# A change to a kernel

A Trainium2 kernel in Tile. Each change is traced through the code before it is run; then its result is given, and at the end why.

## The inputs

From the reference program:

~~~python
D_MODEL = 2048
BATCH = 1
SEQ = 512
DEPTH = 1
A_HEADS = 8
A_HEAD_DIM = 64
A_Q_RANK = 384
A_KV_RANK = 256
IDX_HEADS = 16
IDX_DIM = 64
DSA_TOPK = 256
DSA_Q_BLOCK = 128
SSM_GROUP = 16
SSM_GROUPS = 32
SSM_WIDTH = SSM_GROUP * SSM_GROUPS
SSM_STATE = 64
C_HEADS = 8
C_HEAD_DIM = 64
MOBA_BLOCK = 256
MOBA_TOPK = 3
MOBA_Q_BLOCK = 32
N_BRANCH = 3
BRANCH_WIDTH = 512
D_FF = 256 * math.ceil(8 * D_MODEL / 3 / 256)
CONV_WIDTH = 3
REL_BUCKETS = 32
REL_MAX_DIST = 128
LN_EPS = 1e-5
NEG_INF = -1e30
DEEPNORM_ALPHA = (2 * DEPTH) ** 0.25
DEEPNORM_BETA = (8 * DEPTH) ** -0.25
IN_SPLITS = (A_Q_RANK, A_KV_RANK, IDX_DIM, IDX_HEADS, SSM_WIDTH,
             C_HEADS * C_HEAD_DIM, C_HEADS * C_HEAD_DIM, C_HEADS * C_HEAD_DIM,
             N_BRANCH * D_MODEL)
IN_WIDTH = sum(IN_SPLITS)
kernel_name = 'dsa_s5_moba_gated_hybrid'
F32 = jnp.float32
_first_inputs = setup_inputs
_narrow_inputs = setup_inputs
~~~

The reference program's inputs, by name, type and shape:

~~~text
x: float32 [1, 512, 2048]
rel_bias: float32 [32, 16]
w_in: float32 [1, 2048, 8912]
cq_gain: float32 [1, 384]
ckv_gain: float32 [1, 256]
w_uq: float32 [1, 384, 8, 64]
w_uk: float32 [1, 256, 8, 64]
w_uv: float32 [1, 256, 8, 64]
w_qidx: float32 [1, 384, 16, 64]
lam_re: float32 [1, 32, 64]
lam_im: float32 [1, 32, 64]
log_step: float32 [1, 32]
b_re: float32 [1, 32, 64, 16]
b_im: float32 [1, 32, 64, 16]
c_re: float32 [1, 32, 16, 64]
c_im: float32 [1, 32, 16, 64]
d_skip: float32 [1, 512]
w_glu: float32 [1, 512, 512]
b_glu: float32 [1, 512]
w_branch: float32 [1, 3, 512, 2048]
w_out: float32 [1, 2048, 2048]
ln1_g: float32 [1, 2048]
ln1_b: float32 [1, 2048]
w_up: float32 [1, 2048, 11264]
conv_w: float32 [1, 3, 11264]
conv_b: float32 [1, 11264]
w_down: float32 [1, 5632, 2048]
ln2_g: float32 [1, 2048]
ln2_b: float32 [1, 2048]
~~~

## The kernel

This version passes the check below. Parts that the changes do not touch are left out, as marked.

~~~python
import math
from contextlib import ExitStack
import concourse.bass as bass
import concourse.tile as tile
from concourse import mybir
from concourse.masks import make_identity
from concourse._compat import with_exitstack
F32 = mybir.dt.float32
F32R = mybir.dt.float32r
BF16 = mybir.dt.bfloat16
AF = mybir.ActivationFunctionType
ALU = mybir.AluOpType
AX = mybir.AxisListType
PSUM = bass.MemoryType.PSUM
DRAM = bass.MemoryType.DRAM
RIGHT = "right"
P = 128
T = 512
NT = 4
D = 2048
KD = 16
DFF = 5632
NF = 44
ALPHA = 2.0 ** 0.25
EPS = 1e-5
BIG = 1e30
HP = 2000
WK = 11
SEQ = [0, 0, 1, 3, 3, 3, 3, 3, 0, 0, 1, 1, 1, 1, 1, 1]
AHEAD = [(n, d2) for d2 in range(8) for n in range(3)][-sum(SEQ):]
C_CQ, C_U, C_QC, C_KC, C_VC, C_G = 0, 720, 1232, 1744, 2256, 2768
@with_exitstack
def tile_trunk(ctx: ExitStack, tc: tile.TileContext, x, rel_bias, w_in, cq_gain, ckv_gain,
               w_uq, w_uk, w_uv, w_qidx, lam_re, lam_im, log_step, b_re, b_im, c_re, c_im,
               d_skip, w_glu, b_glu, w_branch, w_out, ln1_g, ln1_b, w_up, conv_w, conv_b,
               w_down, ln2_g, ln2_b, onehot, out):
    nc = tc.nc
    cp = ctx.enter_context(tc.tile_pool(name="cp", bufs=1))
    xp = ctx.enter_context(tc.tile_pool(name="xp", bufs=32))
    ring = ctx.enter_context(tc.tile_pool(name="ring", bufs=2))
    tx = ctx.enter_context(ExitStack())
    thp = tx.enter_context(tc.tile_pool(name="thp", bufs=2))
    ps = ctx.enter_context(tc.tile_pool(name="ps", bufs=1, space=PSUM))
    dr = ctx.enter_context(tc.tile_pool(name="dr", bufs=1, space=DRAM))
    def mm_bank():
        return ps.tile([P, 512], F32, tag="mm", name="mmb", bufs=4)
    def at_bank():
        return ps.tile([P, 512], F32, tag="at", name="atb", bufs=3)
    tp_bank = at_bank
    def av_bank():
        return ps.tile([P, 512], F32, tag="av", name="avb", bufs=1)
    def load_raw(w2, k0, nk, c0, n):
        raw = ring.tile([P, nk, n], F32, tag="raw", name="raw", bufs=3)
        nc.sync.dma_start(raw, w2[k0 * P:(k0 + nk) * P, c0:c0 + n].rearrange("(k p) n -> p k n", p=P))
        return raw
    def split_w(wh, wl, raw):
        with tc.high_priority(HP):
            nc.scalar.activation(wh, raw, AF.Copy)
            nc.vector.tensor_sub(wl, raw, wh.bitcast(F32))
    def wunit(w2, k0, nk, c0, n):
        raw = load_raw(w2, k0, nk, c0, n)
        wh = ring.tile([P, nk, n], F32R, tag="wh", name="wh")
        wl = ring.tile([P, nk, n], F32R, tag="wl", name="wl")
        split_w(wh, wl, raw)
        return wh, wl
    def split(dst_h, dst_l, src, scale=1.0):
        nc.scalar.activation(dst_h, src, AF.Copy, scale=scale)
        if scale == 1.0:
            nc.vector.tensor_sub(dst_l, src, dst_h.bitcast(F32))
        else:
            nc.vector.scalar_tensor_tensor(dst_l, src, scale, dst_h.bitcast(F32),
                                           op0=ALU.mult, op1=ALU.subtract)
    def mm3(o, ah, al, bh, bl, start, stop):
        nc.tensor.matmul(o, ah, bh, start=start, stop=False)
        nc.tensor.matmul(o, ah, bl, start=False, stop=False)
        nc.tensor.matmul(o, al, bh, start=False, stop=stop)
    def gemm_w(w2, cols, xs, kq=4):
        nk = len(xs)
# ... lines 79 to 91 left out
    def pair_unit(src, k0, nk, p):
        raw = ring.tile([P, nk, 2, P], F32, tag="raw", name="raw", bufs=3)
        for a in range(2):
            nc.sync.dma_start(raw[:, :, a], src[:, k0:k0 + nk, a, p * P:(p + 1) * P])
        wh = ring.tile([P, nk, 2, P], F32R, tag="wh", name="wh")
        wl = ring.tile([P, nk, 2, P], F32R, tag="wl", name="wl")
        split_w(wh, wl, raw)
        return wh, wl
    def gemm_pair(src, p, xs=None):
        xs = xs or xT
        banks = mm_bank(), mm_bank()
        for k0 in range(0, KD, 4):
            wh, wl = pair_unit(src, k0, 4, p)
            for a in range(2):
                for k in range(4):
                    kk = k0 + k
                    mm3(banks[a], wh[:, k, a], wl[:, k, a], xs[kk][0], xs[kk][1], kk == 0, kk == KD - 1)
        return banks
    ident = cp.tile([P, P], F32, name="ident")
    make_identity(nc, ident)
    identb = cp.tile([P, P], BF16, name="identb")
    nc.vector.tensor_copy(identb, ident)
    halfn = cp.tile([P, 4], F32, name="halfn")
    nc.gpsimd.memset(halfn, -0.5)
    mside = ctx.enter_context(ExitStack())
    def right(stack, name, bufs=1):
        with tc.using_default_side(RIGHT):
            return stack.enter_context(tc.tile_pool(name=name, bufs=bufs, reuse_waits="tile"))
    osp = right(mside, "osp")
    ds = right(mside, "ds")
    def s5_pow_e(pool, y, name):
        sh = list(y.shape)
        n_ = [0]
        def tl(dt=F32):
            n_[0] += 1
            return pool.tile(sh, dt, tag=f"pe{n_[0]}", name=f"pe{n_[0]}")
        v = nc.vector
# ... lines 129 to 142 left out
    s5 = mside.enter_context(ExitStack())
    sp = right(s5, "sp")
    lhsB = sp.tile([96, 4, 2, 4, P], F32R, name="lhsB")
    lbd = dr.tile([3, P, 2, 512], F32, name="lbd")
    ctr = sp.tile([P, 4, P], F32, name="ctr")
    cti = sp.tile([P, 4, P], F32, name="cti")
    ebc = sp.tile([P, 16, 32], F32, name="ebc")
    ebs = sp.tile([P, 16, 32], F32, name="ebs")
    cs = sp.tile([P, 9, 16], F32, name="cs")
    sn = sp.tile([P, 9, 16], F32, name="sn")
    er = sp.tile([P, 16], F32, name="er")
    def s5_params():
        v = nc.vector
        pp = tmp.enter_context(tc.tile_pool(name="s5p", bufs=1))
        rows_ = []
        for nm, src in (("lr", lam_re), ("li", lam_im)):
            r = pp.tile([16, P], F32, name="r" + nm)
            nc.scalar.dma_start(r, src[0].rearrange("(q g) n -> q (g n)", g=2))
            rows_.append(r)
        ls = pp.tile([16, 2], F32, name="ls")
        nc.scalar.dma_start(ls, log_step[0].rearrange("(q g) -> q g", g=2))
        lsr = pp.tile([16, P], F32, name="lsr")
# ... lines 165 to 169 left out
        lam = pp.tile([P, 48], F32, name="lam")
        v.tensor_copy(lam, tb[:, 0:48])
        lr, li, lg = lam[:, 0:16], lam[:, 16:32], lam[:, 32:48]
        st = s5_pow_e(pp, lg, "st")
        a = pp.tile([P, 16], F32, name="a")
        v.tensor_mul(a, lr, st)
        th = pp.tile([P, 9, 16], F32, name="th")
        v.tensor_mul(th[:, 0], li, st)
        e_ = s5_pow_e(pp, a, "ea")
        v.tensor_copy(er, e_)
# ... lines 180 to 184 left out
        k = pp.tile([P, 9, 16], F32, name="kk")
        u = pp.tile([P, 9, 16], F32, name="uu")
        z = pp.tile([P, 9, 16], F32, name="zz")
        S = pp.tile([P, 9, 16], F32, name="SS")
        C = pp.tile([P, 9, 16], F32, name="CC")
# ... lines 190 to 206 left out
        cm1 = pp.tile([P, 9, 16], F32, name="cm1")
        v.scalar_tensor_tensor(cm1, S, -2.0, S, op0=ALU.mult, op1=ALU.mult)
        v.tensor_scalar(cs, cm1, 1.0, None, op0=ALU.add)
        nr = pp.tile([P, 16], F32, name="nr")
        ni = pp.tile([P, 16], F32, name="ni")
        t0 = pp.tile([P, 16], F32, name="t0")
        den = pp.tile([P, 16], F32, name="den")
        cr = pp.tile([P, 16], F32, name="cr")
        ci = pp.tile([P, 16], F32, name="ci")
# ... lines 216 to 231 left out
        B = []
        for nm, src in (("br", b_re), ("bi", b_im)):
            b = pp.tile([P, 16, 16], F32, name=nm)
# ... lines 235 to 238 left out
        m0 = pp.tile([P, 16, 16], F32, name="m0")
        m1 = pp.tile([P, 16, 16], F32, name="m1")
        for c, (i0, i1, op) in enumerate(((0, 1, ALU.subtract), (1, 0, ALU.add))):
            bm = pp.tile([P, 16, 2, 16], F32, tag="bm", name="bm", bufs=2)
# ... lines 243 to 253 left out
            bh = pp.tile([P, 4, P], F32R, tag="bh", name="bh")
            bl = pp.tile([P, 4, P], F32R, tag="bl", name="bl")
# ... lines 256 to 258 left out
        for c, (src, dst, sg) in enumerate(((c_re, ctr, 1.0), (c_im, cti, -1.0))):
            tb = tp_bank()
            cd = xin.tile([P, 4, 2, 64], F32, tag="xi", name="cd")
            for h in range(2):
                nc.scalar.dma_start(cd[:, :, h], src[0].rearrange("(q g) p n -> (g p) q n", q=4))
            for G in range(4):
                nc.tensor.transpose(tb[:, G * P:(G + 1) * P], cd[:, G].rearrange("p a n -> p (a n)"), ident)
            nc.vector.memset(dst, 0.0)
            for g in range(2):
                hf = slice(64 * g, 64 * g + 64)
                sel = lambda t_: t_[hf].rearrange("p (q g c) -> p q g c", g=2, c=16)[:, :, g, :]
                v.tensor_scalar(sel(dst.rearrange("p q c -> p (q c)")), sel(tb), sg, None, op0=ALU.mult)
        v.memset(ebc[:, :, 0:1], 1.0)
        v.memset(ebs[:, :, 0:1], 0.0)
        ta = pp.tile([P, 16, 16], F32, name="ta")
        tb_ = pp.tile([P, 16, 16], F32, name="tb_")
        for k in range(5):
            L = 1 << k
# ... lines 277 to 289 left out
    xin = tmp.enter_context(tc.tile_pool(name="xin", bufs=8))
    for kq in range(4):
        xi = []
        for t in range(NT):
            xt = xin.tile([P, 512], F32, tag="xi", name="xi")
            nc.sync.dma_start(xt, x2[t * P:(t + 1) * P, kq * 512:(kq + 1) * 512])
            xi.append(xt)
        for k in range(4):
# ... lines 298 to 300 left out
            h = xp.tile([P, T], F32R, tag="x", name="xh")
            l = xp.tile([P, T], F32R, tag="x", name="xl")
# ... lines 303 to 306 left out
            next(s5_gen)
    def columns(pool, name, row_ap, nrow, dst=None):
        r = pool.tile([nrow, P], F32, name="r_" + name)
        nc.scalar.dma_start(r, row_ap)
        tb = tp_bank()
        nc.tensor.transpose(tb[:, :nrow], r, ident[:nrow, :nrow])
        c = (dst or cp).tile([P, nrow], F32, name="c_" + name)
        nc.vector.tensor_copy(c, tb[:, :nrow])
        return c
    rows = lambda v, n: v[0].rearrange("(r p) -> r p", p=P)
    rwp = tmp.enter_context(tc.tile_pool(name="rwp", bufs=1))
    cqg = columns(rwp, "cqg", rows(cq_gain, 3), 3)
    ckvg = columns(rwp, "ckvg", rows(ckv_gain, 2), 2)
    dsk = columns(rwp, "dsk", rows(d_skip, 4), 4)
    bglu = columns(rwp, "bglu", rows(b_glu, 4), 4)
    nc.vector.tensor_scalar(bglu, bglu, 0.5, None, op0=ALU.mult)
    fdr = dr.tile([16, 23, 640], F32, name="fdr")
    def t5_rows():
        with tc.using_default_side(RIGHT), tc.tile_pool(name="t5", bufs=1, reuse_waits="tile") as t5:
            oh = t5.tile([32, 640], F32, name="oh")
            nc.sync.dma_start(oh, onehot)
            rb = t5.tile([32, 16], F32, name="rb")
            nc.sync.dma_start(rb, rel_bias)
            fr = t5.tile([16, 640], F32, name="fr")
            tb = tp_bank()
            nc.tensor.matmul(tb[:16, :512], rb, oh[:, 0:512], start=True, stop=True)
            nc.vector.tensor_copy(fr[:, 0:512], tb[:16, :512])
            nc.vector.memset(fr[:, 512:640], BIG)
            nc.sync.dma_start(fdr, fr[:, None, :].to_broadcast([16, 23, 640]))
    mx = ctx.enter_context(ExitStack())
    def w2k(name, w=512, dt=F32):
        return wk.tile([P, w], dt, tag="w", name=name)
    def q_stacks(bank, scale):
        sa = qp.tile([P, T], F32R, tag="q", name="sa")
        sb = qp.tile([P, T], F32R, tag="q", name="sb")
        nc.scalar.activation(sa[0:64], bank[0:64], AF.Copy, scale=scale)
        nc.vector.scalar_tensor_tensor(sa[64:128], bank[0:64], scale, sa[0:64].bitcast(F32),
                                       op0=ALU.mult, op1=ALU.subtract)
        nc.scalar.activation(sb[64:128], bank[64:128], AF.Copy, scale=scale)
        nc.vector.scalar_tensor_tensor(sb[0:64], bank[64:128], scale, sb[64:128].bitcast(F32),
                                       op0=ALU.mult, op1=ALU.subtract)
        return sa, sb
    def k_stacks(bank):
        ka = qp.tile([P, T], F32R, tag="q", name="ka")
        kb = qp.tile([P, T], F32R, tag="q", name="kb")
        la = qp.tile([P, T], F32R, tag="q", name="la")
        lb = qp.tile([P, T], F32R, tag="q", name="lb")
        nc.scalar.activation(ka[0:64], bank[0:64], AF.Copy)
        nc.scalar.activation(kb[64:128], bank[64:128], AF.Copy)
        nc.vector.tensor_sub(la[0:64], bank[0:64], ka[0:64].bitcast(F32))
        nc.vector.tensor_sub(lb[64:128], bank[64:128], kb[64:128].bitcast(F32))
# ... lines 358 to 362 left out
    def v_store(bank, t):
        src = bank.rearrange("p (a c d) -> p a c d", a=2, c=2)
        nc.scalar.activation(vh[:, t, :, 0::2, :], src, AF.Copy)
        nc.vector.tensor_sub(vl[:, t, :, 0::2, :], src, vh[:, t, :, 0::2, :].bitcast(F32))
    POFF = (0, 128, 384, 768)
    def logits(head, hd, qs, kst, mask):
        s, kk, kl = qs[hd], kst[0][hd], kst[1][hd]
        strip = w2k("strip")
        f = fdr[head]
        nc.gpsimd.dma_start(strip, bass.AP(tensor=f.tensor, offset=f.offset + 127,
                                           ap=[[640 - 16, 8], [640 - 1, 16], [1, 512]]))
        pt = vp.tile([P, 1280], F32, tag="pt", name="pt", bufs=2)
        mn = cp.tile([P, NT], F32, tag="mn", name="mn", bufs=3)
        sm = cp.tile([P, NT], F32, tag="sm", name="sm", bufs=3)
        rs = cp.tile([P, NT], F32, tag="rs", name="rs", bufs=3)
        for i in range(NT):
            W = P * (i + 1)
            lb = at_bank()
            qi = slice(i * P, (i + 1) * P)
            nc.tensor.matmul(lb[:, :W], s[:, qi], kk[:, :W], start=True, stop=False)
            mk = mask is not None and i > 0
            nc.tensor.matmul(lb[:, :W], s[:, qi], kl[:, :W], start=False, stop=not mk)
            if mk:
                nc.tensor.matmul(lb[:, :W], identb, mask[i], start=False, stop=True)
            p_ = pt[:, POFF[i]:POFF[i] + W]
            nc.vector.tensor_tensor_reduce(p_, lb[:, :W], strip[:, 384 - i * P:384 - i * P + W],
                                           1.0, 3e38, ALU.add, ALU.min, mn[:, i:i + 1])
            nc.scalar.activation(p_, p_, AF.Exp, bias=mn[:, i:i + 1], scale=-1.0,
                                 accum_out=sm[:, i:i + 1])
        nc.vector.reciprocal(rs, sm)
        for i in range(NT):
            p_ = pt[:, POFF[i]:POFF[i] + P * (i + 1)]
            nc.vector.tensor_scalar(p_, p_, rs[:, i:i + 1], None, op0=ALU.mult)
        return pt
    def values(pr, hd, pt, avb):
# ... lines 398 to 411 left out
    def o_tile(n, c):
        pool = osp if n == 1 else op_
        oT[n, c] = pool.tile([P, T], F32, name=f"o{n}{c}")
        return oT[n, c]
    uT = [None] * 4
    ysp = [None] * 4
    def s5_u(g):
        for pr, bank in enumerate(gemm_w(w_in2, (C_U + 256 * g, C_U + 256 * g + 256), xT)):
            nc.scalar.activation(o_tile(1, 2 * g + pr), bank, AF.Copy)
    def u_split(G):
        h, l = w2k("uh", dt=F32R), w2k("ul", dt=F32R)
        split(h, l, oT[1, G])
        us = [qp.tile([P, T], F32R, tag="q", name="us") for _ in range(4)]
        for q in range(4):
            for j, t_ in enumerate((h, l, h)):
                nc.sync.dma_start(us[q][32 * j:32 * j + 32].bitcast(F32), t_[32 * q:32 * q + 32].bitcast(F32))
        return us
    def s5_tile(G):
# ... lines 430 to 433 left out
        for q in range(4):
            pr = 4 * G + q
            rw = slice(32 * q, 32 * q + 32)
            ec, es = w2k("ec"), w2k("es")
            s.activation(ec[:, 0:32], ebc[:, pr], AF.Copy)
            s.activation(es[:, 0:32], ebs[:, pr], AF.Copy)
            ta = w2k("ta")
            for k in range(5, 9):
                L = 1 << k
                ck, sk = cs[:, k, pr:pr + 1], sn[:, k, pr:pr + 1]
                s.activation(ta[:, 0:L], es[:, 0:L], AF.Copy, scale=sk)
                s.activation(ta[:, L:2 * L], ec[:, 0:L], AF.Copy, scale=sk)
                v.scalar_tensor_tensor(ec[:, L:2 * L], ec[:, 0:L], ck, ta[:, 0:L], op0=ALU.mult, op1=ALU.subtract)
                v.scalar_tensor_tensor(es[:, L:2 * L], es[:, 0:L], ck, ta[:, L:2 * L], op0=ALU.mult, op1=ALU.add)
# ... lines 448 to 469 left out
            yb = av_bank()
            nc.tensor.matmul(yb[rw], ctr[:, G, rw], t[0], start=True, stop=False, tile_position=(0, 32 * q))
            nc.tensor.matmul(yb[rw], cti[:, G, rw], t[3], start=False, stop=True, tile_position=(0, 32 * q))
            v.scalar_tensor_tensor(y[rw], uf[rw], dsk[rw, G:G + 1], yb[rw], op0=ALU.mult, op1=ALU.add)
        a = w2k("a")
        s.activation(a, y, AF.Square)
# ... lines 476 to 479 left out
    def s5_glu():
# ... lines 481 to 489 left out
        for G in range(4):
            a = w2k("a")
            nc.scalar.activation(a, banks[G], AF.Tanh, bias=bglu[:, G:G + 1], scale=0.5)
            o = oT[1, G]
            nc.vector.scalar_tensor_tensor(o, a, 1.0, o, op0=ALU.add, op1=ALU.mult)
    cqT = [(ds.tile([P, T], F32R, name=f"cqh{i}"), ds.tile([P, T], F32R, name=f"cql{i}")) for i in range(3)]
    ckT = [(ds.tile([P, T], F32R, name=f"ckh{i}"), ds.tile([P, T], F32R, name=f"ckl{i}")) for i in range(2)]
    kia = sp.tile([P, T], F32R, name="kia")
    kil = sp.tile([P, T], F32R, name="kil")
    widx = ds.tile([P, NT, 16], F32, name="widx")
    ones = cp.tile([P, 1], F32, name="ones")
    nc.vector.memset(ones, 1.0)
    def rms_apply(banks, gains, dst, width):
        n = len(banks)
        cg, sq = [], []
        for i, b in enumerate(banks):
            q_ = w2k("sq")
            nc.scalar.activation(q_, b, AF.Square)
            sq.append(q_)
            c = w2k("cg")
            nc.vector.tensor_scalar(c, b, gains[:, i:i + 1], None, op0=ALU.mult)
            cg.append(c)
        sb = tp_bank()
        for t in range(NT):
            for i in range(n):
                nc.tensor.matmul(sb[:, t:t + 1], sq[i][:, t * P:(t + 1) * P], ones,
                                 start=i == 0, stop=i == n - 1)
        ms = ds.tile([P, NT], F32, tag="ms", name="ms", bufs=2)
        nc.vector.tensor_scalar(ms, sb[:, 0:NT], 1.0 / width, EPS, op0=ALU.mult, op1=ALU.add)
        rt = ds.tile([P, NT], F32, tag="rt", name="rt", bufs=2)
        nc.gpsimd.tensor_tensor(rt, ms, halfn[:, 0:NT], ALU.pow)
        r = tp_bank()
        for t in range(NT):
            nc.tensor.transpose(r[:, t * P:(t + 1) * P], rt[:, t:t + 1].to_broadcast([P, P]), ident)
        for c, (h, l) in zip(cg, dst):
            nc.vector.tensor_mul(c, c, r)
            split(h, l, c)
    def dsa_in():
        ba = gemm_w(w_in2, (0, 256), xT)
        bb = gemm_w(w_in2, (256, 512), xT)
        rms_apply([ba[0], ba[1], bb[0]], cqg, cqT, 384)
        bc = gemm_w(w_in2, (512, 720), xT)
        rms_apply([bb[1], bc[0]], ckvg, ckT, 256)
        kw = bc[1]
        nc.scalar.activation(kia[0:64], kw[0:64], AF.Copy)
        nc.scalar.activation(kia[64:128], kw[0:64], AF.Copy)
        nc.vector.tensor_sub(kil[0:64], kw[0:64], kia[0:64].bitcast(F32))
        nc.vector.tensor_copy(kil[64:128], kil[0:64].bitcast(F32))
        wi = w2k("wi")
        nc.scalar.activation(wi[0:16], kw[64:80], AF.Copy, scale=0.25)
        tb = tp_bank()
        for t in range(NT):
# ... lines 542 to 544 left out
    cneg = sp.tile([P, 512], BF16, name="cneg")
# ... lines 546 to 548 left out
    acc = [None] + [sp.tile([P, P * (i + 1)], F32, name=f"acc{i}") for i in range(1, NT)]
    def dsa_index(gs):
        wq2 = w_qidx[0].rearrange("r h d -> r (h d)")
        for g in gs:
            banks = gemm_w(wq2, (256 * g, 256 * g + 256), cqT, kq=3)
            for pr in range(2):
                qs = q_stacks(banks[pr], 0.125)
                for hd in range(2):
                    h = 4 * g + 2 * pr + hd
                    for i in range(1, NT):
                        W = P * (i + 1)
                        qi = slice(i * P, (i + 1) * P)
                        lb = at_bank()
                        nc.tensor.matmul(lb[:, :W], qs[hd][:, qi], kia[:, :W], start=True, stop=False)
                        nc.tensor.matmul(lb[:, :W], qs[hd][:, qi], kil[:, :W], start=False, stop=True)
                        rl = w2k("rl")
                        nc.scalar.activation(rl[:, :W], lb[:, :W], AF.Relu)
                        prev = cneg[:, 384 - i * P:512] if h == 0 else acc[i]
                        nc.vector.scalar_tensor_tensor(acc[i], rl[:, :W], widx[:, i, h:h + 1], prev,
                                                       op0=ALU.mult, op1=ALU.add)
    def dsa_topk():
        ii = range(1, NT)
        wrk = {i: w2k("wrk")[:, :P * (i + 1)] for i in ii}
        m8 = {i: ds.tile([P, 8], F32, name=f"m8{i}") for i in ii}
# ... lines 573 to 580 left out
        for i in ii:
            W = P * (i + 1)
# ... lines 583 to 585 left out
            ng = ds.tile([P, 1], F32, tag="ng", name="ng", bufs=3)
# ... lines 587 to 592 left out
            masks[i] = ds.tile([P, W], BF16, name=f"mask{i}")
# ... lines 594 to 597 left out
    def dsa_v(g):
        wh, wl = wunit(wuv2, 0, 2, 256 * g, 256)
        for t in range(NT):
            ts_ = slice(t * P, (t + 1) * P)
            if t % 2 == 0:
                vb = mm_bank()
            o = vb[:, (t % 2) * 256:(t % 2) * 256 + 256]
            for k in range(2):
                ch, cl_ = ckT[k]
                mm3(o, ch[:, ts_], cl_[:, ts_], wh[:, k], wl[:, k], k == 0, k == 1)
            v_store(o, t)
    def dsa_qk(p):
        qb, = gemm_w(wuq2, (P * p, P * p + P), cqT, kq=3)
        kb, = gemm_w(wuk2, (P * p, P * p + P), ckT, kq=2)
        return q_stacks(qb, -0.125), k_stacks(kb)
# ... lines 613 to 627 left out
    def moba_qk(p):
        src = w_in2[:, C_QC:C_VC].rearrange("(k p) (a n) -> p k a n", p=P, a=2)
        qb, kb = gemm_pair(src, p)
        return q_stacks(qb, -0.125), k_stacks(kb)
    gw = w_in2[:, C_G:]
    thd = dr.tile([len(AHEAD), P, 2, T], F32, name="thd")
    def gate(n, d2):
        th = thp.tile([P, 2, T], F32, tag="th", name="th")
        for i, b in enumerate(gemm_w(gw, (n * D + 256 * d2, n * D + 256 * d2 + 256), xT)):
            nc.scalar.activation(th[:, i], b, AF.Tanh, scale=0.5)
        return th
    ahead = list(AHEAD)
    def gates_ahead(k):
        for _ in range(k):
            if ahead:
                j = len(AHEAD) - len(ahead)
                nc.scalar.dma_start(thd[j], gate(*ahead.pop(0)))
# ... lines 645 to 647 left out
    wk = mx.enter_context(tc.tile_pool(name="wk", bufs=WK, reuse_waits="tile"))
    qp = mx.enter_context(tc.tile_pool(name="qp", bufs=7, reuse_waits="tile"))
# ... lines 650 to 652 left out
    for q in range(4):
        for j in range(3):
            nc.sync.dma_start(lhsB[32 * j:32 * j + 32, q].rearrange("p c g s -> p c (g s)").bitcast(F32),
                              lbd[j, 32 * q:32 * q + 32])
    for g in range(4):
# ... lines 658 to 665 left out
    ox = mside.enter_context(ExitStack())
    op_ = right(ox, "op")
    vx = mside.enter_context(ExitStack())
    vp = right(vx, "vp")
    vh = vp.tile([P, NT, 2, 3, 64], F32R, name="vh")
    vl = vp.tile([P, NT, 2, 3, 64], F32R, name="vl")
# ... lines 672 to 675 left out
    def attend(n, v_, qk_, h0, mk, seq):
        v_(0)
        cur = qk_(0)
        for p in range(4):
# ... lines 680 to 685 left out
            for hd in range(2):
                values(p % 2, hd, pts[hd], avb)
            nc.scalar.activation(o_tile(n, p), avb, AF.Copy)
            gates_ahead(seq[p])
            if p == 1:
# ... lines 691 to 695 left out
    OSC = (1.0, 0.25, 1.0)
    bx = ExitStack()
    bp = bx.enter_context(tc.tile_pool(name="bp", bufs=1))
    ohl = {}
    for n in (2, 1, 0):
        for c in range(4):
            h = bp.tile([P, T], F32R, name=f"oh{n}{c}")
            l = bp.tile([P, T], F32R, name=f"ol{n}{c}")
            split(h, l, oT[n, c], OSC[n])
            ohl[n, c] = (h, l)
    mside.close()
    mp = right(mside, "mp")
    mg = [mp.tile([P, T], F32, name=f"mg{d}") for d in range(KD)]
    for d2 in range(KD // 2):
        for n in range(3):
            if (n, d2) in AHEAD:
                th = thp.tile([P, 2, T], F32, tag="th", name="th")
                nc.sync.dma_start(th, thd[AHEAD.index((n, d2))])
            else:
                th = gate(n, d2)
            ys = gemm_w(w_branch[0, n], (256 * d2, 256 * d2 + 256), [ohl[n, c_] for c_ in range(4)])
            for i in range(2):
                m = mg[2 * d2 + i]
                if n == 0:
                    nc.vector.scalar_tensor_tensor(m, th[:, i], 1.0, ys[i], op0=ALU.add, op1=ALU.mult)
                else:
                    nc.vector.scalar_tensor_tensor(th[:, i], th[:, i], 1.0, ys[i], op0=ALU.add, op1=ALU.mult)
                    nc.gpsimd.tensor_add(m, m, th[:, i])
    mT = []
    for d in range(KD):
        h = xp.tile([P, T], F32R, tag="x", name="mh")
        l = xp.tile([P, T], F32R, tag="x", name="ml")
# ... lines 728 to 732 left out
    lp = ctx.enter_context(tc.tile_pool(name="lp", bufs=1))
    xq1 = ctx.enter_context(tc.tile_pool(name="xq1", bufs=16, reuse_waits="tile"))
    rx = ExitStack()
    rp = rx.enter_context(tc.tile_pool(name="rp", bufs=1, reuse_waits="tile"))
    res = rp.tile([P, NT, D], F32, name="res")
    lx = ExitStack()
    bcp = right(lx, "bcp")
    xr = right(lx, "xr")
    cwc = lp.tile([P, 3 * 88], F32, name="cwc")
    with tc.tile_pool(name="rwp2", bufs=1) as rwp:
        cbc = columns(rwp, "cb", rows(conv_b, 88), 88, lp)
        r = rwp.tile([88, 3, P], F32, name="r_cw")
        nc.scalar.dma_start(r, conv_w[0].rearrange("j (f p) -> f j p", p=P))
        tb = tp_bank()
        for j in range(3):
            nc.tensor.transpose(tb[:, j * 88:(j + 1) * 88], r[:, j], ident[:88, :88])
        nc.vector.tensor_copy(cwc, tb[:, :3 * 88])
    stats = lp.tile([P, NT, 5, 6], F32, name="stats")
    resd = dr.tile([P, NT, D], F32, name="resd")
    actd = dr.tile([NF, P, T], F32, name="actd")
    def bcast(pool, v, name):
        t_ = pool.tile([P, D], F32, name=name)
        nc.sync.dma_start(t_, bass.AP(tensor=v.tensor, offset=v.offset, ap=[[0, P], [1, D]]))
        return t_
    def layer_norm_stats(t, n):
        mv = lp.tile([P, 2], F32, tag="mv", name="mv", bufs=4)
        nc.vector.bn_aggr(mv, stats[:, t, 0:n])
        v_ = lp.tile([P, 1], F32, tag="ve", name="ve", bufs=4)
        nc.vector.tensor_scalar(v_, mv[:, 1:2], EPS, None, op0=ALU.add)
        r_ = lp.tile([P, 1], F32, tag="rr", name="rr", bufs=4)
        nc.gpsimd.tensor_tensor(r_, v_, halfn[:, 0:1], ALU.pow)
        return mv[:, 0:1], r_
    def tok_mm(bank, t, ah, al, bh, bl, st, sp_):
        ts_ = slice(t * P, (t + 1) * P)
        mm3(bank, ah[:, ts_], al[:, ts_], bh, bl, st, sp_)
    def residual(t, c, c0, n, xt, bank):
        cs_ = slice(c0, c0 + n)
        nc.vector.scalar_tensor_tensor(res[:, t, cs_], xt[:, t], ALPHA, bank, op0=ALU.mult, op1=ALU.add)
        nc.vector.bn_stats(stats[:, t, c], res[:, t, cs_])
    def norm(t, c):
        cs_ = slice(1024 * c, 1024 * c + 1024)
        mu, r_ = mvs[t]
        y = res[:, t, cs_]
        nc.vector.scalar_tensor_tensor(y, y, mu, g1b[:, cs_], op0=ALU.subtract, op1=ALU.mult)
        nc.vector.scalar_tensor_tensor(y, y, r_, b1b[:, cs_], op0=ALU.mult, op1=ALU.add)
        nc.scalar.dma_start(resd[:, t, cs_], y)
    g1b, b1b = bcast(bcp, ln1_g[0], "g1b"), bcast(bcp, ln1_b[0], "b1b")
    mvs = {}
    for c in range(4):
        c0, n = 512 * c, 512
        xt = xr.tile([P, NT, n], F32, tag="xt", name="xt")
        nc.sync.dma_start(xt, x2[:, c0:c0 + n].rearrange("(t p) n -> p t n", p=P))
        banks = [mm_bank() for _ in range(NT)]
        for k0 in range(0, KD if c < 3 else KD // 2, 2):
            wh, wl = wunit(w_out[0], k0, 2, c0, n)
            for k in range(2):
# ... lines 789 to 796 left out
        for k0 in range(KD // 2, KD, 2):
            raw = load_raw(w_out[0], k0, 2, c0, n)
            for k in range(2):
                wh = xp.tile([P, 512], F32R, tag="x", name="lwh")
                wl = xp.tile([P, 512], F32R, tag="x", name="lwl")
                split_w(wh, wl, raw[:, k])
                ws.append((wh, wl))
        for t in range(NT):
            for kk in range(KD // 2, KD):
                tok_mm(banks[t], t, mT[kk][0], mT[kk][1], *ws[kk - KD // 2], False, kk == KD - 1)
            residual(t, c, c0, n, xt, banks[t])
    def norm_tile(t):
        mvs[t] = layer_norm_stats(t, 4)
        for c in range(2):
            norm(t, c)
    def turn(i0, hb, kk):
        tb = av_bank() if (i0, hb) == (0, 1) else at_bank()
        for k in range(2):
            for i in range(2):
                c0 = (8 * hb + 2 * kk + k) * P
                nc.tensor.transpose(tb[:, (2 * k + i) * P:(2 * k + i + 1) * P], res[:, i0 + i, c0:c0 + P], ident)
        return tb
    X = {}
    def block(name, kk, pool, src):
        h = pool.tile([P, 512], F32R, tag="x", name="x1h")
        l = pool.tile([P, 512], F32R, tag="x", name="x1l")
        split(h, l, src)
        for k in range(2):
            X[name, 2 * kk + k] = (h[:, 256 * k:256 * k + 256], l[:, 256 * k:256 * k + 256])
    with tc.high_priority(100):
# ... lines 827 to 830 left out
        for kk in range(4):
            block("a12", kk, xq1, turn(0, 1, kk))
    for t in range(2, 4):
        norm_tile(t)
    lx.close()
    ux = ExitStack()
    upp = right(ux, "upp")
    xq2 = right(ux, "xq2", 10)
    x21, s2 = [], []
    for kk in range(4):
        b21, b22, b11 = turn(2, 0, kk), turn(2, 1, kk), turn(0, 0, kk)
        x21.append(xq2.tile([P, 512], F32, tag="x", name="x21"))
        nc.scalar.activation(x21[kk], b21, AF.Copy)
        q1 = xq2.tile([P, 512], F32, tag="x", name="q1")
        nc.vector.tensor_sub(q1, x21[kk], b22)
        s2.append(xq2.tile([P, 512], F32, tag="x", name="s2"))
# ... lines 847 to 849 left out
    for kk in range(4):
        s3 = xq2.tile([P, 512], F32, tag="x", name="s3")
        nc.vector.tensor_sub(s3, turn(0, 0, kk), x21[kk])
        block("s3", kk, xp, s3)
    for kk in range(4):
        block("a22", kk, xp, turn(2, 1, kk))
    for kk in range(4):
        nc.vector.tensor_add(s2[kk], s2[kk], turn(0, 1, kk))
        block("q4", kk, xq2, s2[kk])
    rx.close()
    NPRE = 5
    upl = ux.enter_context(tc.tile_pool(name="upl", bufs=1, reuse_waits="tile"))
    wus = w_up[0].rearrange("(k p) (a n) -> p k a n", p=P, a=2)
    def wblock(kh, a, j):
        if a == 0:
            raw = ring.tile([P, 8, P], F32, tag="raw", name="raw", bufs=3)
        else:
            raw = upl.tile([P, 8, P], F32, tag="raw2", name="raw2", bufs=3)
        nc.sync.dma_start(raw, wus[:, 8 * kh:8 * kh + 8, a, j * P:(j + 1) * P])
        return raw
    nhl = [0]
    def hl(src):
        nhl[0] += 1
        pool, n_ = (upl, "3") if nhl[0] % 3 == 0 else (ring, "")
        wh = pool.tile([P, 8, P], F32R, tag="wh" + n_, name="wh")
        wl = pool.tile([P, 8, P], F32R, tag="wl" + n_, name="wl")
        split_w(wh, wl, src)
        return wh, wl
    def wsum(eng, a, b):
        t_ = upl.tile([P, 8, P], F32, tag="ts", name="ts", bufs=3)
        with tc.high_priority(HP):
            eng.tensor_add(t_, a, b)
        return t_
    def prod(bank, src, name, first):
        wh, wl = hl(src)
        for k in range(8):
            xh, xl = X[name, k]
            for n, (a, b) in enumerate(((wh, xh), (wh, xl), (wl, xh))):
                nc.tensor.matmul(bank, a[:, k], b, start=first and k == 0 and n == 0,
                                 stop=k == 7 and n == 2, skip_group_check=True)
    def chain_bank(j):
        return mm_bank()[:, 0:256]
    LO, HI = slice(0, 256), slice(256, 512)
    def pre(j, w11, w21):
        A = chain_bank(j)
        p1 = upp.tile([P, 256], F32, tag="p1", name="p1", bufs=NPRE + 1)
        c11 = upp.tile([P, 256], F32, tag="c11", name="c11", bufs=NPRE + 1)
        prod(A, w11, "a11", True)
        nc.scalar.activation(p1, A, AF.Copy)
        return A, p1, c11, w21
    def pre_end(st):
        A, p1, c11, w21 = st
        prod(A, w21, "a12", False)
        nc.scalar.activation(c11, A, AF.Copy)
        return p1, c11
    def conv(h_, f):
        c_ = upl.tile([P, T], F32, tag="cv", name="cv", bufs=3)
        nc.scalar.activation(c_, h_, AF.Identity, scale=cwc[:, 2 * 88 + f:2 * 88 + f + 1], bias=cbc[:, f:f + 1])
        for j, s_ in ((1, 1), (0, 2)):
            nc.vector.scalar_tensor_tensor(c_[:, s_:], h_[:, :T - s_], cwc[:, j * 88 + f:j * 88 + f + 1],
                                           c_[:, s_:], op0=ALU.mult, op1=ALU.add)
        return c_
    def up_pair(j, done):
        w11, w12 = wblock(0, 0, j), wblock(0, 1, j)
        t1 = wsum(nc.vector, w11, w12)
        st = None if done else pre(j, w11, None)
        w22 = wblock(1, 1, j)
        t2 = wsum(nc.gpsimd, t1, w22)
        B, C = chain_bank(j), chain_bank(j)
        prod(B, t2, "s2", True)
        prod(C, t1, "q1", True)
        w21 = wblock(1, 0, j)
        if done:
            p1, c11 = done
        else:
            p1, c11 = pre_end(st[:3] + (w21,))
        hf1 = upl.tile([P, T], F32, tag="hf1", name="hf1", bufs=2)
        nc.scalar.activation(hf1[:, LO], c11, AF.Copy)
        t3 = wsum(nc.vector, w12, w22)
        t4 = wsum(nc.gpsimd, t2, w21)
        u2 = upl.tile([P, 256], F32, tag="u", name="u2", bufs=2)
        nc.vector.tensor_add(u2, B, p1)
        prod(B, t3, "s3", False)
        u3 = upl.tile([P, 256], F32, tag="u", name="u3", bufs=2)
        nc.vector.tensor_add(u3, B, p1)
        hf2 = upl.tile([P, T], F32, tag="hf2", name="hf2", bufs=2)
        nc.vector.tensor_sub(hf2[:, HI], C, u3)
        Dk = chain_bank(j)
        prod(Dk, t4, "a22", True)
        nc.vector.tensor_add(hf1[:, HI], Dk, u3)
        prod(C, w22, "q4", False)
        nc.vector.tensor_sub(hf2[:, LO], C, u2)
        ca = conv(hf1, j)
        cv = conv(hf2, 44 + j)
        nc.scalar.activation(ca, ca, AF.Gelu_apprx_tanh)
        nc.gpsimd.tensor_mul(ca, ca, cv)
        nc.scalar.dma_start(actd[j], ca)
    done = {}
    for j in range(NPRE):
        w11, w21 = wblock(0, 0, j), wblock(1, 0, j)
        done[j] = pre_end(pre(j, w11, w21))
    for j in range(NF):
        up_pair(j, done.get(j))
    ux.close()
    NL = 8
    wd = w_down[0]
    ax = ctx.enter_context(tc.tile_pool(name="ax", bufs=1, reuse_waits="tile"))
    dx = ctx.enter_context(tc.tile_pool(name="dx", bufs=1, reuse_waits="tile"))
    y_ = dx.tile([P, NT, D], F32, name="yo")
    def act_hl(f, held):
        raw = ax.tile([P, T], F32, tag="af", name="af", bufs=4)
        nc.sync.dma_start(raw, actd[f])
        if held:
            h = xq1.tile([P, T], F32R, tag="x", name="ah")
            l = xq1.tile([P, T], F32R, tag="x", name="al")
        else:
            h = ax.tile([P, T], F32R, tag="ah", name="ah", bufs=3)
            l = ax.tile([P, T], F32R, tag="al", name="al", bufs=3)
        with tc.high_priority(HP):
            split(h, l, raw)
        return h, l
    def act_first():
        raw = ring.tile([P, 2, T], F32, tag="raw", name="raw", bufs=3)
        nc.sync.dma_start(raw, actd[0:2].rearrange("f p t -> p f t"))
        h = ring.tile([P, 2, T], F32R, tag="wh", name="fah")
        l = ring.tile([P, 2, T], F32R, tag="wl", name="fal")
        with tc.high_priority(HP):
            split(h, l, raw)
        return [(h[:, i], l[:, i]) for i in range(2)]
    def late(dst, src, behind):
        nc.vector.tensor_copy(dst[:, 0:1], behind[:, 0:1].bitcast(F32))
        nc.sync.dma_start(dst, src)
    def bc_src(v):
        return bass.AP(tensor=v.tensor, offset=v.offset, ap=[[0, P], [1, D]])
    def w_hl(f, u, held):
        raw = ring.tile([P, 1024], F32, tag="raw", name="raw", bufs=3)
        nc.sync.dma_start(raw, wd[f * P:(f + 1) * P, 1024 * u:1024 * u + 1024])
        ws = []
        if held:
            for c in range(2):
                wh = xp.tile([P, 512], F32R, tag="x", name="dwh")
                wl = xp.tile([P, 512], F32R, tag="x", name="dwl")
                split_w(wh, wl, raw[:, 512 * c:512 * c + 512])
                ws.append((wh, wl))
        else:
            wh = ring.tile([P, 1024], F32R, tag="wh", name="wh")
            wl = ring.tile([P, 1024], F32R, tag="wl", name="wl")
# ... lines 997 to 999 left out
    def down_mm(banks, t, a, w, f):
        ts_ = slice(t * P, (t + 1) * P)
        for n, (x_, m_) in enumerate(((0, 0), (0, 1), (1, 0))):
            for c in range(2):
                nc.tensor.matmul(banks[t][c], a[x_][:, ts_], w[c][m_],
                                 start=f == 0 and n == 0, stop=f == NF - 1 and n == 2)
    def take(t, u, banks):
        for c in range(2):
            cs_ = slice(1024 * u + 512 * c, 1024 * u + 512 * c + 512)
            nc.vector.scalar_tensor_tensor(y_[:, t, cs_], y_[:, t, cs_], ALPHA, banks[t][c], op0=ALU.mult, op1=ALU.add)
        for c in range(2):
            cs_ = slice(1024 * u + 512 * c, 1024 * u + 512 * c + 512)
            nc.vector.bn_stats(stats[:, t, 2 * u + c], y_[:, t, cs_])
    def finish(t):
        mu, r_ = layer_norm_stats(t, 4)
        for c in (3, 0, 1, 2):
            cs_ = slice(c * 512, (c + 1) * 512)
            y = y_[:, t, cs_]
            if c == 3:
                nm = lp.tile([P, 1], F32, tag="nm", name="nm", bufs=4)
# ... lines 1020 to 1023 left out
                nc.gpsimd.tensor_add(y, y, b2b[:, cs_])
            else:
                nc.vector.scalar_tensor_tensor(y, y, mu, g2b[:, cs_], op0=ALU.subtract, op1=ALU.mult)
                nc.vector.scalar_tensor_tensor(y, y, r_, b2b[:, cs_], op0=ALU.mult, op1=ALU.add)
            nc.sync.dma_start(out[0, t * P:(t + 1) * P, cs_], y)
    g2b = dx.tile([P, D], F32, name="g2b")
    b2b = dx.tile([P, D], F32, name="b2b")
    LATE = {8 + 6 * t: (y_[:, t], resd[:, t]) for t in range(NT)}
    LATE.update({32: (g2b, bc_src(ln2_g[0])), 38: (b2b, bc_src(ln2_b[0]))})
    for u in range(2):
        banks = [[mm_bank(), mm_bank()], [mm_bank(), mm_bank()], [at_bank(), at_bank()], [at_bank(), av_bank()]]
        last = NF if u == 0 else NF - NL
        if u == 0:
            first = act_first()
        for f in range(last):
            a = first[f] if u == 0 and f < 2 else act_hl(f, False)
            w = w_hl(f, u, False)
            if u == 0 and f in LATE:
                late(*LATE[f], a[1])
# ... lines 1043 to 1054 left out
_INS = ['x', 'rel_bias', 'w_in', 'cq_gain', 'ckv_gain', 'w_uq', 'w_uk', 'w_uv', 'w_qidx',
        'lam_re', 'lam_im', 'log_step', 'b_re', 'b_im', 'c_re', 'c_im', 'd_skip', 'w_glu', 'b_glu',
        'w_branch', 'w_out', 'ln1_g', 'ln1_b', 'w_up', 'conv_w', 'conv_b', 'w_down', 'ln2_g', 'ln2_b']
_OUTS = [((1, 512, 2048), 'float32')]
def _bucket_onehot():
    import numpy as np
    n = np.maximum(511 - np.arange(640), 0)
    ratio = np.log(np.maximum(n, 1).astype(np.float32) / np.float32(16)) / np.float32(math.log(8.0))
    large = np.minimum(16 + (ratio * np.float32(16)).astype(np.int32), 31)
    bucket = np.where(n < 16, n, large)
    oh = np.zeros((32, 640), np.float32)
    oh[bucket, np.arange(640)] = -1.0
    return oh
def kernel(**inputs):
# ... lines 1069 to 1077 left out
    for name, a in given.items():
        arrays[f"in_{name}_dram"] = a
        args.append(nc.dram_tensor(f"in_{name}_dram", a.shape, _mybir.dt.from_np(a.dtype), kind="ExternalInput").ap())
    for i, (shape, dtype) in enumerate(_OUTS):
        dt = _mybir.dt.from_np(_np.dtype(dtype))
        args.append(nc.dram_tensor(f"out_{i}_dram", shape, dt, kind="ExternalOutput").ap())
# ... lines 1084 to 1089 left out
~~~

## The check

Each version is built for the chip and then run in the instruction-level simulator with its race detector on. The run must end, and the outputs must be finite and agree with the reference within bounds. A version can fail by a data race, a semaphore race, a deadlock, NaN or inf, wrong values, a read of memory that it has not written, or a refusal by the build. The simulator fills memory that was never written with NaN and refuses most reads of bytes that still belong to an earlier tile. Tile gives a tile its slot at its first write; tiles of one tag take their slots in the order in which the code first writes them, while other ready work may be reordered; a deadlock over slots is found when the kernel is built.

## Change 1, to the kernel above

~~~diff
--- before.py
+++ after.py
@@ -111,7 +111,8 @@
     make_identity(nc, ident)
     identb = cp.tile([P, P], BF16, name="identb")
     nc.vector.tensor_copy(identb, ident)
-    halfn = cp.tile([P, 4], F32, name="halfn")
+    vec = cp.tile([P, 18], F32, name="vec")
+    halfn = vec[:, 0:4]
     nc.gpsimd.memset(halfn, -0.5)
     mside = ctx.enter_context(ExitStack())
     def right(stack, name, bufs=1):
@@ -310,15 +311,15 @@
         nc.scalar.dma_start(r, row_ap)
         tb = tp_bank()
         nc.tensor.transpose(tb[:, :nrow], r, ident[:nrow, :nrow])
-        c = (dst or cp).tile([P, nrow], F32, name="c_" + name)
+        c = lp.tile([P, nrow], F32, name="c_" + name) if dst is None else dst
         nc.vector.tensor_copy(c, tb[:, :nrow])
         return c
     rows = lambda v, n: v[0].rearrange("(r p) -> r p", p=P)
     rwp = tmp.enter_context(tc.tile_pool(name="rwp", bufs=1))
-    cqg = columns(rwp, "cqg", rows(cq_gain, 3), 3)
-    ckvg = columns(rwp, "ckvg", rows(ckv_gain, 2), 2)
-    dsk = columns(rwp, "dsk", rows(d_skip, 4), 4)
-    bglu = columns(rwp, "bglu", rows(b_glu, 4), 4)
+    cqg = columns(rwp, "cqg", rows(cq_gain, 3), 3, vec[:, 5:8])
+    ckvg = columns(rwp, "ckvg", rows(ckv_gain, 2), 2, vec[:, 8:10])
+    dsk = columns(rwp, "dsk", rows(d_skip, 4), 4, vec[:, 10:14])
+    bglu = columns(rwp, "bglu", rows(b_glu, 4), 4, vec[:, 14:18])
     nc.vector.tensor_scalar(bglu, bglu, 0.5, None, op0=ALU.mult)
     fdr = dr.tile([16, 23, 640], F32, name="fdr")
     def t5_rows():
@@ -372,9 +373,8 @@
         nc.gpsimd.dma_start(strip, bass.AP(tensor=f.tensor, offset=f.offset + 127,
                                            ap=[[640 - 16, 8], [640 - 1, 16], [1, 512]]))
         pt = vp.tile([P, 1280], F32, tag="pt", name="pt", bufs=2)
-        mn = cp.tile([P, NT], F32, tag="mn", name="mn", bufs=3)
-        sm = cp.tile([P, NT], F32, tag="sm", name="sm", bufs=3)
-        rs = cp.tile([P, NT], F32, tag="rs", name="rs", bufs=3)
+        st = cp.tile([P, 3, NT], F32, tag="mn", name="mn", bufs=3)
+        mn, sm, rs = st[:, 0], st[:, 1], st[:, 2]
         for i in range(NT):
             W = P * (i + 1)
             lb = at_bank()
@@ -497,7 +497,7 @@
     kia = sp.tile([P, T], F32R, name="kia")
     kil = sp.tile([P, T], F32R, name="kil")
     widx = ds.tile([P, NT, 16], F32, name="widx")
-    ones = cp.tile([P, 1], F32, name="ones")
+    ones = vec[:, 4:5]
     nc.vector.memset(ones, 1.0)
     def rms_apply(banks, gains, dst, width):
         n = len(banks)
@@ -740,13 +740,14 @@
     xr = right(lx, "xr")
     cwc = lp.tile([P, 3 * 88], F32, name="cwc")
     with tc.tile_pool(name="rwp2", bufs=1) as rwp:
-        cbc = columns(rwp, "cb", rows(conv_b, 88), 88, lp)
+        cbc = columns(rwp, "cb", rows(conv_b, 88), 88)
         r = rwp.tile([88, 3, P], F32, name="r_cw")
         nc.scalar.dma_start(r, conv_w[0].rearrange("j (f p) -> f j p", p=P))
         tb = tp_bank()
         for j in range(3):
             nc.tensor.transpose(tb[:, j * 88:(j + 1) * 88], r[:, j], ident[:88, :88])
         nc.vector.tensor_copy(cwc, tb[:, :3 * 88])
+    lp.tile([P, 40], F32, name="lpad")
     stats = lp.tile([P, NT, 5, 6], F32, name="stats")
     resd = dr.tile([P, NT, D], F32, name="resd")
     actd = dr.tile([NF, P, T], F32, name="actd")
@@ -835,6 +836,7 @@
     lx.close()
     ux = ExitStack()
     upp = right(ux, "upp")
+    upp.tile([P, 80], F32, name="upad")
     xq2 = right(ux, "xq2", 10)
     x21, s2 = [], []
     for kk in range(4):
@@ -858,6 +860,7 @@
         block("q4", kk, xq2, s2[kk])
     rx.close()
     NPRE = 5
+    OFF = 56
     upl = ux.enter_context(tc.tile_pool(name="upl", bufs=1, reuse_waits="tile"))
     wus = w_up[0].rearrange("(k p) (a n) -> p k a n", p=P, a=2)
     def wblock(kh, a, j):
@@ -871,8 +874,8 @@
     def hl(src):
         nhl[0] += 1
         pool, n_ = (upl, "3") if nhl[0] % 3 == 0 else (ring, "")
-        wh = pool.tile([P, 8, P], F32R, tag="wh" + n_, name="wh")
-        wl = pool.tile([P, 8, P], F32R, tag="wl" + n_, name="wl")
+        wh, wl = (pool.tile([P, 9 * P], F32R, tag=n + n_, name=n)[:, OFF:OFF + 8 * P]
+                  .rearrange("p (k n) -> p k n", k=8) for n in ("wh", "wl"))
         split_w(wh, wl, src)
         return wh, wl
     def wsum(eng, a, b):
~~~

### Trace

1. The hunks, in order.
 - `vec` [P,18] replaces `halfn`, which becomes columns 0:4.
 - `columns` takes `dst` as a view to fill; with none it allocates from `lp`. The four gain columns go to 5:8, 8:10, 10:14 and 14:18 of `vec`.
 - In `logits`, one `st` [P,3,4] with 3 bufs replaces the tags `mn`, `sm` and `rs`.
 - `ones` becomes `vec[:, 4:5]`.
 - `cbc` drops its `lp` argument.
 - `lpad` [P,40] is added to `lp`, and `upad` [P,80] to `upp`.
 - `OFF = 56`. In `hl`, `wh` and `wl` become windows of [P,1152] tiles, under tags `wh`/`wl` in `ring` and `wh3`/`wl3` in `upl`.

2. Do the `vec` columns overlap or go unwritten? The ranges are 0:4, 4, 5:8, 8:10, 10:14 and 14:18, which cover 18 columns disjointly. `nc.gpsimd.memset(halfn, -0.5)` writes 0:4. `nc.vector.memset(ones, 1.0)` writes 4, and `rms_apply` is called after that line. `nc.vector.tensor_copy(c, tb[:, :nrow])` writes widths 3, 2, 4 and 4, equal to the ranges. The scaling of `bglu` is in place on 14:18. Every reader of a column has its writer earlier in the code under the same name, and Tile orders the accesses of one tile. These bytes are sound.

3. Is the `lp` name in `columns` bound when it is used? The first four calls pass `dst`, so the conditional does not evaluate `lp.tile`. The `cbc` call comes after `lp = ctx.enter_context(...)`, and the closure finds it. The shape is [P,88] with `nrow` 88. A view tested by `dst is None` involves no truth value of an access pattern.

4. The `st` tile: `mn`, `sm`, `rs` are `st[:, 0]`, `st[:, 1]`, `st[:, 2]`, each [P,4]. For i=0, `mn[:, 0:1]` is written by the reduce, then read as bias by the Exp, whose `accum_out` writes `sm[:, 0:1]`; i=3 does the same at column 3. `nc.vector.reciprocal(rs, sm)` follows all four. There is one allocation per `logits` call and nothing outside the call is seen holding it. Three slots rotate as the earlier three tags did. Reads follow writes.

5. The `hl` window: 9*128 = 1152 elements, and 56 + 1024 = 1080, so the slice ends inside the tile. The rearrange to (8,128) is contiguous, and the start is 224 B past the tile, a multiple of 4. `split_w` writes all 1024 elements and `prod` reads `a[:, k]` for k=0..7 only, so the unwritten 56 and 72 elements at the ends are never read. Partitions come from dim 0 and the free step is 1. The operands are legal for ScalarE, VectorE and TensorE.

6. What does the window cost? Slots of a tag take the maximum tile size. `ring` has bufs=2, and its `wh` and `wl` were at most 1024 elements in the printed uses (`wunit(w_out[0], k0, 2, c0, n)` gives 2*512; `pair_unit` gives 4*2*128; `w_hl` gives 1024). They are now 1152 elements, 4608 B, so four slots grow by 512 B each: 2048 B. `wh3` and `wl3` in `upl` with bufs=1 add 1024 B. The up projection has many pools open, so the total there must be formed.

7. Bytes per partition during the up phase before the change, with small tiles padded to 32 B.
 - `cp`: `ident` 512, `identb` 256, `halfn` 32, nine `mn`/`sm`/`rs` slots 288, four gain columns 128, `ones` 32. Sum 1248.
 - `xp`: 32*2048 = 65536.
 - `ring`: raw 3*4096, wh 2*4096, wl 2*4096 = 28672.
 - `lp`: cwc 1056, cb 352, stats 480, and mv, ve, rr, nm at 4*32 each = 512. Sum 2400.
 - `xq1`: 16*2048 = 32768.
 - `upp`: p1 and c11, each (NPRE+1)*1024 = 6144. Sum 12288.
 - `xq2`: 10*2048 = 20480.
 - `upl`: raw2 12288, wh3 4096, wl3 4096, ts 12288, cv 6144, hf1 4096, hf2 4096, u 2048. Sum 49152.
 The total is 212544 B. The Trainium skill's SBUF page gives 224 KiB active less a 16 KiB descriptor scratch, about 208 KiB usable, which is 212992 B. The passing kernel therefore fits with a few hundred bytes to spare, on this count.

8. Are all of these open together? `xq1` and `lp` are on `ctx` and stay to the end; `xp` and `ring` likewise. `upp`, `xq2` and `upl` are on `ux`, closed only after the `up_pair` loop. `res` (32 KiB) is gone by `rx.close()` before `upl` opens, and `lx.close()` ends `bcp` and `xr`. The close of `tx` (`thp`, 8 KiB) and of `bx` is in unprinted lines; were either still open, the earlier total would already exceed the limit, so they are taken as closed.

9. After the change.
 - `cp`: 512 + 256 + `vec` 72 padded to 96 + `st` 48 padded to 64, times 3 = 192. Sum 1056.
 - `xp` 65536; `ring` 12288 + 4*4608 = 30720; `lp` 2400 + 160 = 2560; `xq1` 32768.
 - `upp` 12288 + 320 = 12608; `xq2` 20480; `upl` 49152 + 1024 = 50176.
 The total is 215904 B, which exceeds about 208 KiB by about 3,000 B.

10. Could the pads be free, being never written? Without `lpad` and `upad` the total is 215424 B, still about 2,600 B over. Could the saving in `cp` cover it? It is 192 B against 3072 B for the windows. Could left and right sides overlap? The right-side pools and the left-side pools share one partition's space, so both count. Omitted lines could only add tiles to these pools or, in `kernel`, set a different scratch size; the latter is not shown, and the exact figure the builder allows is the remaining doubt.

11. The remaining places: matmul flags, PSUM tags and bank counts (4+3+1 = 8) are untouched, no DMA is added, and semaphores are generated by Tile. No race or ordering question arises from the diff.

12. Weighing: the accesses themselves trace clean, and the one fault is space. The widened `wh`/`wl` slots need 3072 B more where only a few hundred bytes were free, so opening `upl` beside `xq2`, `upp`, `xq1`, `xp` and `ring` should find no room. That is met while building, before any simulation. The forecast is a refusal by the build for lack of SBUF, with the unseen size of the scratch as the chief way it could pass.

Verdict before the run: the build refuses it (chance of passing: 22 in 100).

### Result

The version was refused by the build.

~~~text
ValueError: Not enough space for pool "upl" with 49 kb per partition, max_allocated=0 in MemoryType.SB. There was 46 kb per partition left
  Pool allocated at kernel.py:864
  line 1088, in kernel: tile_trunk(tc, *args)
~~~

## Trying a fix

Step 9 found this: `upl` is 50176 B, the message's 49 kb, and the other pools leave about 47,100 B, its 46 kb. A repair must free about 3,000 B. One `raw2` slot frees 4096 B and keeps the windows and pads, whereas trimming the windows to 1080 elements frees only 1728 B.

~~~diff
--- before.py
+++ after.py
@@ -868,5 +868,5 @@
             raw = ring.tile([P, 8, P], F32, tag="raw", name="raw", bufs=3)
         else:
-            raw = upl.tile([P, 8, P], F32, tag="raw2", name="raw2", bufs=3)
+            raw = upl.tile([P, 8, P], F32, tag="raw2", name="raw2", bufs=2)
         nc.sync.dma_start(raw, wus[:, 8 * kh:8 * kh + 8, a, j * P:(j + 1) * P])
         return raw
~~~

`upl` falls to 46080 B against about 47,100 B, leaving about 1,000 B. Each `up_pair` takes two `raw2` tiles, `w12` and `w22`. With two slots each waits for its namesake of the previous pair, whose last reads, `t3` and the `q4` product, precede it in the code, so no cycle of slots forms. The down phase totals about 202272 B. The remaining risk is a second fault in the unprinted lines or in the windowed operands. Chance of passing: 88 in 100.

The patched version passed the check.

The run confirms that one `raw2` slot is space enough and that no further fault hid behind the refusal; the patched version was not run on a chip. It says nothing of the exact bytes spare. The patch cures the fault for the check and keeps every line of the change. It gives up one staging buffer of the `a == 1` blocks, so a third such load cannot be in flight beside two held ones.

## Why change 1 failed

The rule is the budget of the Trainium skill's SBUF page, 224 KiB less the 16 KiB scratch: every pool open at once must fit in it, each tag counted at its largest tile times its slots. Before the change, 4096 B `wh` and `wl` slots kept the up phase inside that budget, with a few hundred bytes to spare.

On a chip. The build refuses this version, so no program exists and nothing reaches a chip.

The trace in hindsight. Steps 6, 7 and 9 decided it: the widened slots were priced and the up-phase total was formed in bytes. Recounted, 212544 B before, 215904 B after and about 3,000 B over all hold.

The message agrees with the limit that step 10 left in doubt, but its rounded figures do not separate the 480 B of the pads from the rest. The patched version, at 211808 B by the same count, fits.

Step 8 rested on left-out lines for the close of `tx` and `bx`, argued from the small margin. It did not list `mp` (32 KiB) or `mx`, whose closing is likewise unprinted; the same margin covers them.

To carry over. When a change widens the largest tile of a tag, multiply the growth by the slots of that tag, in every pool it reaches. Then add up, in bytes, the pools open together in the fullest phase against about 208 KiB per partition.
